# A change to a kernel

A Trainium2 kernel in raw Bass. Each change is traced through the code before it is run; then its result is given, and at the end why.

## The inputs

From the reference program:

~~~python
D_MODEL = 1024
BATCH = 1
SEQ = 256
DEPTH = 2
HEAD_DIM = 64
SWA_Q_HEADS = 8
SWA_KV_HEADS = 2
SWA_WINDOW = 128
SB_HEADS = 8
SB_Q_BLOCK = 128
MOBA_HEADS = 8
MOBA_BLOCK = 256
MOBA_TOPK = 3
MOBA_Q_CHUNK = 16
BRANCH_WIDTH = 512
N_BRANCHES = 3
D_FF = 2816
CONV_WIDTH = 3
ROPE_THETA = 10000.0
RMS_EPS = 1e-6
IN_SIZES = (
    SWA_Q_HEADS * HEAD_DIM, SWA_KV_HEADS * HEAD_DIM, SWA_KV_HEADS * HEAD_DIM,
    SB_HEADS * HEAD_DIM, SB_HEADS * HEAD_DIM, SB_HEADS * HEAD_DIM,
    MOBA_HEADS * HEAD_DIM, MOBA_HEADS * HEAD_DIM, MOBA_HEADS * HEAD_DIM,
    N_BRANCHES * D_MODEL,
)
D_IN = sum(IN_SIZES)
CHUNK = 64
Q_BLOCK = 128
ROPE_BASE = 10000.0
LN_EPS = 1e-5
NEG = -1e30
RET_HEADS = 4
RET_DIM = 64
RET_W = RET_HEADS * RET_DIM
MLA_HEADS = 8
MLA_NOPE = 64
MLA_ROPE = 32
MLA_V = 64
MLA_Q_RANK = 256
MLA_KV_RANK = 128
MLA_W = MLA_HEADS * MLA_V
MLSTM_HEADS = 4
MLSTM_DIM = 64
MLSTM_W = MLSTM_HEADS * MLSTM_DIM
MLSTM_CONV = 4
MIX_W = RET_W + MLA_W + MLSTM_W
TOP_K = 2
def setup_inputs(seed=0):
    out = dict(first_inputs(seed))
    for name, value in second_inputs(seed + 1).items():
        if name != "x":
            out[name + "_2"] = value
    return out
def setup_inputs(seed=0):
    import zlib
    import numpy as np
    out = dict(_drawn_inputs(seed))
    spreads = {}
    factors = {'norm_mix': 2.988,
     'sinks': 4.243,
     'conv_b': 4.336,
     'ret_gn_w_2': 27.938,
     'mla_q_norm_w_2': 8.0,
     'mla_kv_norm_w_2': 8.0,
     'mlstm_conv_b_2': 7.128,
     'mlstm_b_i_2': 24.879,
     'mlstm_gn_w_2': 32.802,
     'ln1_w_2': 3.454,
     'ln1_b_2': 3.196,
     'ln2_w_2': 3.613,
     'ln2_b_2': 3.276}
    for name, (base, spread) in spreads.items():
        noise = np.random.default_rng([zlib.crc32(name.encode()), seed]).standard_normal(out[name].shape)
        drawn = base * np.exp(spread * noise) if base else spread * noise
        out[name] = jnp.asarray(drawn.astype(out[name].dtype))
    for name, factor in factors.items():
        out[name] = (out[name] * factor).astype(out[name].dtype)
    return out
~~~

## The kernel

This version passes the check below. Parts that the changes do not touch are left out, as marked.

~~~python
import itertools
from contextlib import ExitStack, contextmanager
import numpy as np
import concourse.bass as bass
from concourse import mybir
F32 = mybir.dt.float32
F32R = mybir.dt.float32r
I32 = mybir.dt.int32
ALU = mybir.AluOpType
ACT = mybir.ActivationFunctionType
AX = mybir.AxisListType
P = 128
S = 256
TT = S // P
D = 1024
KT = D // P
DEPTH = 2
DH = 64
D_FF = 2816
# ... lines 20 to 26 left out
FF_SUBS = D_FF // 256
# ... lines 28 to 34 left out
class Waits:
# ... lines 36 to 39 left out
        self.chunk = 0
# ... lines 41 to 44 left out
    def next(self, sem, n=1):
        return self._count(sem.name, n, FREE_AT_START.get(sem.name, 0))
# ... lines 47 to 50 left out
    def skip(self, sem, n):
        self._count(sem.name, n, 0)
    def product_done(self, behind=0):
        return self.rings * RAW + (self.chunk - AHEAD - behind)
    @contextmanager
    def repeat(self, count, per, end=lambda: None):
        before, turns, chunk, rings = dict(self.passed), dict(self.turns), self.chunk, self.rings
        with self.engine.Fori(0, count) as i:
            for name, n in per.items():
                if name != "chunks":
                    self.turns[name] = i * n + turns.get(name, 0)
            if per.get("chunks"):
                self.rings = i * (per["chunks"] // RAW) + rings
            yield i
            found = {k: v - before.get(k, 0) for k, v in self.passed.items() if v != before.get(k, 0)}
            if self.chunk != chunk:
                found["chunks"] = self.chunk - chunk
            assert found == per, f"{self.engine.engine}: a turn waits for {found}, not {per}"
        self.passed, self.turns, self.chunk, self.rings = before, turns, chunk, rings
        for name, n in per.items():
            if name == "chunks":
                if type(count) is int:
                    self.chunk = chunk + count * n
                else:
                    self.rings = count * (n // RAW) + rings
            elif type(count) is int:
                self.passed[name] = before.get(name, 0) + count * n
            else:
                self.turns[name] = count * n + turns.get(name, 0)
    def take(self):
        c, self.chunk = self.chunk, self.chunk + 1
# ... lines 82 to 88 left out
SHARED_TABLES = [("ident", P), ("rot64", P), ("cos64", S), ("sin64", S)]
A_TABLES, A_COLS = table_columns(SHARED_TABLES + [
    ("band", S), ("causal", S), ("before01", 3 * P), ("before", 3 * P), ("tri", P), ("ones", P)])
B_TABLES, B_COLS = table_columns(SHARED_TABLES + [
# ... lines 93 to 103 left out
class Memory:
    def __init__(self, nc, ctx):
# ... lines 106 to 113 left out
        self.hT_hi = sb("hT_hi", [P, KT, S], F32R)
        self.hT_lo = sb("hT_lo", [P, KT, S], F32R)
        self.oT_hi = sb("oT_hi", [P, 12, S], F32R)
        self.oT_lo = sb("oT_lo", [P, 12, S], F32R)
# ... lines 118 to 120 left out
        self.probs = sb("probs", [P, 4, 384])
# ... lines 122 to 130 left out
        self.bank = [ctx.enter_context(nc.psum_tensor(f"bank{i}", [P, 512], F32))[:] for i in range(8)]
# ... lines 132 to 134 left out
        self.w_used = sem("w_used")
        self.to_act = [sem(f"to_act{i}") for i in range(8)]
        self.to_dve = [sem(f"to_dve{i}") for i in range(8)]
        self.free = [sem(f"bank_free{i}") for i in range(8)]
# ... lines 139 to 210 left out
        self.silu_done = sem("silu_done")
        self.hid = sem("hid")
        self.hid_hi = sem("hid_hi")
        self.hid_ready = sem("hid_ready")
# ... lines 215 to 218 left out
    def tab(self, tables, name, a=0, b=None):
        lo, hi = tables[name]
        return self.tables[:, lo + a:hi if b is None else lo + b]
class Engine:
    def __init__(self, nc, mem, engine, isa, before=None):
        self.nc, self.m, self.eng, self.isa = nc, mem, engine, isa
        self.w = before.w if before else Waits(engine)
class Tensor(Engine):
    def __init__(self, nc, mem, engine, isa, before=None):
        super().__init__(nc, mem, engine, isa, before)
        self.known = set()
        self.coming = {}
    def bank(self, b):
        if b in self.known:
            self.known.remove(b)
        else:
            self.eng.wait_ge(self.m.free[b], self.w.reuse(self.m.free[b]))
        return self.m.bank[b]
    def chunk(self):
        slot, _, number = self.w.take()
        self.eng.wait_ge(self.m.lo_ready, number + 1)
        return self.m.w_hi[:, slot, :], self.m.w_lo[:, slot, :]
# ... lines 241 to 245 left out
    def tile(self, x, k):
        if k in self.coming:
            self.eng.wait_ge(self.m.hT_ready, self.w.next(self.m.hT_ready, self.coming.pop(k)))
# ... lines 249 to 257 left out
    def rows(self, outs, w, width, x, kt, k0, total, col=0, n=512, opened=False, t0=0, ks=None):
        hi, lo = (a[:, 0:kt * width].rearrange("p (k c) -> p k c", k=kt) for a in w)
        for k in range(*(ks or (0, kt))):
            for t, out in enumerate(outs):
                xs = tuple(a[:, (t0 + t) * P:(t0 + t + 1) * P] for a in self.tile(x, k0 + k))
                last = self.three(out, xs,
                                  (hi[:, k, col:col + n], lo[:, k, col:col + n]),
                                  k0 + k == 0 and not opened, k0 + k == total - 1)
        return last
    def zero(self, b):
        bank, zeros = self.bank(b), self.m.zeros[:]
# ... lines 269 to 271 left out
    def used(self, last):
        last.then_inc(self.m.w_used, 1)
    def stay_warm(self, n=WARM):
        bank, zeros = self.bank(0), self.m.zeros[:]
# ... lines 276 to 279 left out
        bank, zeros = self.bank(0), self.m.zeros[:]
# ... lines 281 to 283 left out
    def turn_tokens(self, t, banks, ident):
        m = self.m
        self.eng.wait_ge(m.nat_ready, self.w.next(m.nat_ready))
        for j, b in enumerate(banks):
            bank = self.bank(b)
            for i in range(4):
                last = self.isa.transpose(bank[:, i * P:(i + 1) * P], m.x[:, t, (4 * j + i) * P:(4 * j + i + 1) * P], ident)
            last.then_inc(m.to_act[b], 1)
    def turn_half(self, src, half, banks, ident):
        for j, b in enumerate(banks):
# ... lines 294 to 299 left out
            last.then_inc(self.m.to_act[b], 1)
# ... lines 301 to 303 left out
        bank = self.bank(b)
# ... lines 305 to 308 left out
    def turn_rows(self, src, banks, ident, tiles=KT):
        for j, b in enumerate(banks):
# ... lines 311 to 315 left out
            last.then_inc(self.m.to_act[b], 1)
# ... lines 317 to 319 left out
        bank = self.bank(b)
        last = self.isa.matmul(bank[:, 0:n * S], rot, src, start=True, stop=True)
        last.then_inc(m.to_dve[b], 1)
    def scores(self, b, parts):
        bank = self.bank(b)
# ... lines 325 to 332 left out
        bank = self.bank(b)
# ... lines 334 to 395 left out
class Scalar(Engine):
    def settle(self):
        self.eng.drain()
    def split(self, n=1):
        m = self.m
        for _ in range(n):
            slot, loads, _ = self.w.take()
            self.eng.wait_ge(m.raw_full[slot], loads * 16)
            self.isa.copy(m.w_hi[:, slot, :], m.raw[:, slot, :]).then_inc(m.hi_ready, 1)
# ... lines 405 to 420 left out
    def high_turned(self, banks, hi, scales=None, tiles=range(KT)):
        m = self.m
        for j, b in enumerate(banks):
            self.eng.wait_ge(m.to_act[b], self.w.next(m.to_act[b]))
# ... lines 425 to 429 left out
    def turned_out(self, t, banks):
        m = self.m
        for j, b in enumerate(banks):
            self.eng.wait_ge(m.to_act[b], self.w.next(m.to_act[b]))
            self.isa.copy(m.nat[:, t, 512 * j:512 * j + 512], m.bank[b]).then_inc(m.free[b], 1)
            self.eng.drain().then_inc(m.hT_ready, 1)
    def high_tokens(self, t, banks):
        m = self.m
        for j, b in enumerate(banks):
            self.eng.wait_ge(m.to_act[b], self.w.next(m.to_act[b]))
# ... lines 440 to 459 left out
    def softmax_heads(self, tile0, sinks=False):
# ... lines 461 to 463 left out
        for h in range(8):
            self.eng.wait_ge(m.probs_turned, self.w.next(m.probs_turned))
            self.eng.wait_ge(m.weighed, self.w.reuse(m.weighed))
            self.isa.copy(m.probsT[:, h % 2, :], m.bank[4 + h % 2][:, 0:384]).then_inc(m.pt_ready, 1)
# ... lines 468 to 472 left out
    def oT_high(self, h, tile0, out=(6, 7)):
        m = self.m
        if h % 2:
            self.eng.wait_ge(m.weighed, self.w.next(m.weighed, 2))
            self.isa.copy(m.oT_hi[:, tile0 + h // 2, :], m.bank[out[(h // 2) % 2]][:, 0:S]).then_inc(m.act_hi, 1)
    def probs_out(self, h, bank):
# ... lines 479 to 481 left out
        self.isa.copy(m.probsT[:, h % 2, :], m.bank[bank][:, 0:384]).then_inc(m.pt_ready, 1)
class Vector(Engine):
    def settle(self):
        self.eng.drain()
    def split(self, n=1):
        m = self.m
        for _ in range(n):
            slot, _, number = self.w.take()
            self.eng.wait_ge(m.hi_ready, number + 1)
            self.isa.tensor_tensor(m.w_lo[:, slot, :], m.raw[:, slot, :], m.w_hi[:, slot, :].bitcast(F32),
                                   ALU.subtract).then_inc(m.lo_ready, 1)
    def low_half(self, half, banks, hi, lo, scales=None):
        self.low_turned(banks, hi, lo, scales, range(4 * half, 4 * half + 4))
    def low_turned(self, banks, hi, lo, scales=None, tiles=range(KT)):
# ... lines 496 to 509 left out
    def low_tokens(self, t, banks):
        m = self.m
        for j, b in enumerate(banks):
            self.eng.wait_ge(m.act_hi, self.w.next(m.act_hi))
            at = slice(4 * j, 4 * j + 4), slice(t * P, (t + 1) * P)
            self.isa.tensor_tensor(m.hT_lo[(slice(None), *at)], m.bank[b].rearrange("p (k c) -> p k c", k=4),
                                   m.hT_hi[(slice(None), *at)].bitcast(F32), ALU.subtract).then_inc(m.free[b], 1)
# ... lines 517 to 539 left out
    def turned_by_positions(self, b, tile, n, cos, sin, scratch):
# ... lines 541 to 552 left out
        self.isa.tensor_tensor(dst, dst, tmp, ALU.subtract).then_inc(m.roped, 1)
    def maxima(self, h, mask, first, banks=4):
# ... lines 555 to 612 left out
    def oT_low(self, pair, tile0, out=(6, 7)):
# ... lines 614 to 616 left out
        self.isa.tensor_tensor(m.oT_lo[:, tile0 + pair, :], m.bank[b][:, 0:S],
                               m.oT_hi[:, tile0 + pair, :].bitcast(F32), ALU.subtract).then_inc(m.free[b], 1)
# ... lines 619 to 625 left out
        for which in range(2):
# ... lines 627 to 674 left out
class TensorA(Tensor):
    def layer(self, layer):
        m, w = self.m, self.w
        ident = m.tab(A_TABLES, "ident")
# ... lines 679 to 711 left out
    def two_by_halves(self, banks, src, turn_banks, ident, roots=None):
        m = self.m
        hT, chunks = (m.hT_hi, m.hT_lo), []
        self.coming = dict.fromkeys((0, 2), 1)
        for i, bank in enumerate(banks):
            chunks.append(self.chunk())
            self.turned([bank[:, 0:S], bank[:, S:2 * S]], chunks[i], S, hT, KT, ks=(0, 4))
# ... lines 719 to 721 left out
        self.coming = dict.fromkeys((4, 6), 1)
        for i, (bank, c) in enumerate(zip(banks, chunks)):
            if i and roots is not None:
                self.spread_roots(roots, ident)
            self.used(self.turned([bank[:, 0:S], bank[:, S:2 * S]], c, S, hT, KT, ks=(4, KT)))
    def project_halves(self, ident):
        m = self.m
        merged = (m.oT_hi, m.oT_lo)
        for half in range(2):
            banks = [self.bank(4 + 2 * half), self.bank(5 + 2 * half)]
            for k0, kt in ((0, 4), (4, 2), (6, 2)):
                c = self.chunk()
                if half == 0 and k0 == 0:
                    self.coming = dict.fromkeys((0, 2), 1)
                    self.rows(banks, c, 512, merged, kt, k0, KT, ks=(0, 3))
                    self.eng.wait_ge(m.nat_ready, self.w.next(m.nat_ready))
                    self.turn_half(m.nat, 1, (2, 3), ident)
                    last = self.rows(banks, c, 512, merged, kt, k0, KT, ks=(3, 4))
                    self.coming = dict.fromkeys((4, 6), 1)
                else:
                    last = self.rows(banks, c, 512, merged, kt, k0, KT)
                self.used(last)
# ... lines 744 to 746 left out
    def down_a(self, j, turn=None, by_tokens=False):
        m = self.m
        p = j % 3
        self.eng.wait_ge(m.hid_ready, self.w.next(m.hid_ready))
# ... lines 751 to 753 left out
        c, total = self.chunk(), 2 if j == FF_SUBS - 1 else 3
        hid = (m.oT_hi[:, 2 * p:2 * p + 2, :], m.oT_lo[:, 2 * p:2 * p + 2, :])
        if by_tokens:
            for b, t, col in ((4, 0, 0), (6, 0, 512), (5, 1, 0), (7, 1, 512)):
                last = self.rows([m.bank[b]], c, D, hid, 2, 0, total, col=col, opened=True, t0=t)
                last.then_inc(*((m.w_used, 1) if b == 7 else (m.to_dve[b], 1)))
            return
        last = self.rows([m.bank[4], m.bank[5]], c, D, hid, 2, 0, total, opened=j > 0)
        if j == FF_SUBS - 1:
            last.then_inc(m.to_dve[4], 1)
        for k in range(2):
            last = self.rows([m.bank[6], m.bank[7]], c, D, hid, 2, 0, total, col=512, opened=j > 0, ks=(k, k + 1))
            if turn and k == 0:
                turn()
        self.used(last)
    def feed_forward_a(self, layer, ident):
# ... lines 770 to 773 left out
        for j in range(1, FF_SUBS):
            self.up(j % 2)
            if j >= 2:
                self.down_a(j - 2)
        self.down_a(FF_SUBS - 2)
        last = layer + 1 == DEPTH
        self.down_a(FF_SUBS - 1, None if last else next_layer, by_tokens=last)
    def inputs(self, job):
        m, hT = self.m, (self.m.hT_hi, self.m.hT_lo)
        kind, _, b = job
        if kind == "rows":
            banks = [self.bank(x) for x in b]
            for half in range(2):
                self.used(self.rows(banks, self.chunk(), 512, hT, 4, 4 * half, KT))
            return
        bank, c = self.bank(b), self.chunk()
        if kind == "turned":
            last = self.turned([bank[:, 0:S], bank[:, S:2 * S]], c, S, hT, KT)
        else:
            self.turned([bank[:, 0:S]], c, S, hT, KT)
            for t in range(TT):
                last = self.rows([bank[:, S + t * P:S + (t + 1) * P]], c, S, hT, KT, 0, KT, col=P, n=P, t0=t)
        self.used(last)
    def stick_beside_inputs(self):
        m = self.m
        def logits(h):
# ... lines 800 to 802 left out
            self.isa.matmul(bank[:, S:S + P], k[:, P:S], q[:, P:S], start=False, stop=False,
                            skip_group_check=True).then_inc(m.to_act[h % 4], 1)
        def sums(h):
            bank, lom = m.bank[h % 4], m.probs[:, h % 4, :]
            tri, ones = m.tab(A_TABLES, "tri"), m.tab(A_TABLES, "ones")
# ... lines 808 to 837 left out
    def unit(self, u, base=4):
        m = self.m
        gates = [self.bank(base), self.bank(base + 1)]
        for half in range(2):
            c = self.chunk()
            for part in range(2):
                last = self.rows(gates, c, 512, (m.hT_hi, m.hT_lo), 4, 4 * half, KT, ks=(2 * part, 2 * part + 2))
                if part:
                    self.used(last)
                yield
        outs = [self.bank(base + 2), self.bank(base + 3)]
        branch = tuple(a[:, 4 * (u // 2):4 * (u // 2) + 4, :] for a in (m.oT_hi, m.oT_lo))
        c = self.chunk()
        for part in range(2):
            last = self.rows(outs, c, 512, branch, 4, 0, 4, ks=(2 * part, 2 * part + 2))
            if part:
                self.used(last)
            yield
    def project(self, tiles, x=None):
        m = self.m
        acc = [self.bank(b) for b in (4, 5, 6, 7)]
        k0 = 0
        for kt in tiles:
            c = self.chunk()
            for half in range(2):
                last = self.rows(acc[2 * half:2 * half + 2], c, D, x or (m.hT_hi, m.hT_lo), kt, k0, KT, col=512 * half)
                if half == 0 and k0 + kt == KT:
# ... lines 865 to 873 stand in the diff
        m = self.m
        self.eng.wait_ge(m.hid_ready, self.w.next(m.hid_ready))
        c = self.chunk()
        hid = (m.oT_hi[:, 2 * p:2 * p + 2, :], m.oT_lo[:, 2 * p:2 * p + 2, :])
        total = 2 if last_step else 3
        if last_step:
            for b, t, col in ((4, 0, 0), (6, 0, 512), (5, 1, 0), (7, 1, 512)):
                last = self.rows([m.bank[b]], c, D, hid, 2, 0, total, col=col, opened=True, t0=t)
                last.then_inc(*((m.w_used, 1) if b == 7 else (m.to_dve[b], 1)))
            return
# ... lines 884 to 900 stand in the diff
        self.turned_half(0, (0, 1), m.hT_hi, m.cols(layer, NORM_MIX, 4))
        self.split(1)
        self.squares((0,))
        self.turned_half(1, (2, 3), m.hT_hi, m.cols(layer, NORM_MIX + 4, 4))
        self.squares((1,))
        self.split(7 if layer == 0 else 6)
        self.eng.wait_ge(m.rstd, w.next(m.rstd))
        self.inputs_out(STICK_IN[4])
        self.stick_beside_inputs(4)
        self.softmax_beside(0, True)
        self.softmax_beside(8)
        self.split(2)
        self.gates(1)
        self.split(2)
        self.turned_half(0, (0, 1), m.oT_hi)
        self.split(2)
        self.gates(1)
        self.turned_half(1, (2, 3), m.oT_hi)
        self.split(4)
        self.squares((0,))
        self.turned_half(0, (0, 1), m.hT_hi, m.cols(layer, NORM_FFN, 4))
        self.split(2)
        self.squares((1,))
        self.turned_half(1, (2, 3), m.hT_hi, m.cols(layer, NORM_FFN + 4, 4))
        self.eng.wait_ge(m.rstd, w.next(m.rstd))
        for j in range(FF_SUBS):
            self.split(1 if j in (1, 2) else 2)
            self.hidden(j % 3, 1)
        self.split(1)
    def turned_half(self, half, banks, hi, scales=None):
# ... lines 931 to 938 left out
    def inputs_out(self, job):
        m = self.m
        kind, tile, b = job
        self.eng.wait_ge(m.w_used, self.w.product_done())
# ... lines 943 to 950 left out
    def stick_beside_inputs(self, tile0):
        m = self.m
        def magnitude(h):
            if h >= 4:
                self.settle()
            self.eng.wait_ge(m.to_act[h % 4], self.w.next(m.to_act[h % 4]))
# ... lines 957 to 1028 left out
    def hidden(self, p, ahead=0):
        m = self.m
        self.eng.wait_ge(m.silu_in, self.w.next(m.silu_in))
        g = hidden_gate(m)
        self.isa.activation(g, g, ACT.Silu).then_inc(m.silu_done, 1)
        self.split(ahead)
        self.eng.wait_ge(m.hid, self.w.next(m.hid))
        self.isa.copy(m.oT_hi[:, 2 * p:2 * p + 2, :], hidden_value(m)).then_inc(m.hid_hi, 1)
# ... lines 1037 to 1042 left out
def hidden_gate(m):
    return m.probs[:, :, :].rearrange("p a b -> p (a b)")[:, 0:512]
def hidden_value(m):
    return m.probs[:, :, :].rearrange("p a b -> p (a b)")[:, 512:1024].rearrange("p (a b) -> p a b", a=2)
class VectorA(Vector):
    def layer(self, layer):
# ... lines 1049 to 1051 left out
        cos, sin = m.tab(A_TABLES, "cos64"), m.tab(A_TABLES, "sin64")
        if layer == 0:
            self.low_half(0, (0, 1), m.hT_hi, m.hT_lo, m.cols(layer, NORM_MIX, 4))
        self.split(1)
        self.low_half(1, (2, 3), m.hT_hi, m.hT_lo, m.cols(layer, NORM_MIX + 4, 4))
# ... lines 1057 to 1071 left out
        self.softmax_beside(0, m.tab(A_TABLES, "band"), sinks, (2, 3), None)
        self.softmax_beside(8, m.tab(A_TABLES, "causal"), None, (0, 1), 3)
# ... lines 1074 to 1113 left out
        last = self.isa.tensor_copy(m.roots(0), row)
# ... lines 1115 to 1119 left out
    def scaled_out(self, job, behind=0):
        m = self.m
        _, tile, b = job
        self.eng.wait_ge(m.w_used, self.w.product_done(behind))
# ... lines 1124 to 1132 left out
    def stick_beside_inputs(self, tile0, cos, sin):
        m = self.m
        neg = m.tab(A_TABLES, "before")
        def rope(job):
# ... lines 1137 to 1139 left out
            else:
                self.eng.wait_ge(m.w_used, RAW + self.layer_now * A_LAYER + STICK_CHUNKS + 1 + SOFTMAX_IN.index(job))
# ... lines 1142 to 1204 left out
    def gate_in(self, u, base=4, rows=0):
# ... lines 1206 to 1211 left out
        self.eng.wait_ge(m.w_used, self.w.product_done())
# ... lines 1213 to 1216 left out
    def weigh_rows(self, u, base=4):
        m = self.m
        half = u % 2
        self.eng.wait_ge(m.w_used, self.w.product_done())
# ... lines 1221 to 1229 left out
    def add_half(self, half, products=None):
# ... lines 1231 to 1233 left out
        else:
            self.eng.wait_ge(m.w_used, products)
# ... lines 1236 to 1255 left out
    def hidden(self, p, j, ahead=0):
        m = self.m
        gate = hidden_gate(m).rearrange("p (a b) -> p a b", a=2)
        value = hidden_value(m)
        s = j % 3
        for b, dst, half in ((2 * p, gate, 0), (2 * p + 1, value, 1)):
            self.split(half)
            self.settle()
            if j == 0 and half == 0:
                self.roots_out(2)
            self.eng.wait_ge(m.w_used, self.w.product_done())
            scaled = hidden_scaled(m)
            self.isa.tensor_tensor(by_parts(scaled), by_parts(m.bank[b][:]),
                                   m.roots(0).unsqueeze(1).to_broadcast([P, 2, S]), ALU.mult).then_inc(m.free[b], 1)
            self.settle()
            last = self.conv(scaled, dst, j * 16 + (CONV + 8 * half))
            if half == 0:
                last.then_inc(m.silu_in, 1)
            self.settle()
        self.eng.wait_ge(m.silu_done, self.w.next(m.silu_done))
        self.isa.tensor_tensor(value, value, gate, ALU.mult).then_inc(m.hid, 1)
        self.split(ahead)
        self.eng.wait_ge(m.hid_hi, self.w.next(m.hid_hi))
        self.isa.tensor_tensor(m.oT_lo[:, 2 * s:2 * s + 2, :], value, m.oT_hi[:, 2 * s:2 * s + 2, :].bitcast(F32),
                               ALU.subtract).then_inc(m.hid_ready, 1)
# ... lines 1281 to 1286 left out
START_BANKS, NORMED_BANKS = ((0, 1), (2, 3)), ((6, 7), (4, 5))
# ... lines 1288 to 1319 left out
def by_head(ap, h=4):
    return ap.rearrange("p (h d) -> p h d", h=h)
class TensorB(TensorA):
    def mixer(self):
        m, w = self.m, self.w
        ident = m.tab(B_TABLES, "ident")
        rot64, rot32 = m.tab(B_TABLES, "rot64"), m.tab(B_TABLES, "rot32")
        hT = (m.hT_hi, m.hT_lo)
# ... lines 1328 to 1331 left out
        banks = [self.bank(6)[:, 0:384], self.bank(7)[:, 0:384]]
        first, second = self.chunk(), self.chunk()
        self.coming = {0: 1, 4: 1}
# ... lines 1335 to 1337 left out
        self.coming = {0: 1, 4: 1}
        self.used(self.rows(banks[1:2], first, 384, hT, 4, 0, KT, n=384, t0=1))
        self.used(self.rows(banks[1:2], second, 384, hT, 4, 4, KT, n=384, t0=1))
        bank = self.bank(4)
# ... lines 1342 to 1362 left out
        self.used(self.rows([self.bank(1), self.bank(0)], c, D, ckv, 1, 0, 1, col=512))
# ... lines 1364 to 1371 left out
        bank = self.bank(b)
# ... lines 1373 to 1377 left out
    def latent_heads(self, ident):
        m, w = self.m, self.w
        hT = (m.hT_hi, m.hT_lo)
# ... lines 1381 to 1433 left out
    def states(self, ident):
        m, w = self.m, self.w
        hT = (m.hT_hi, m.hT_lo)
        def decays_in(h):
# ... lines 1438 to 1445 left out
            last.then_inc(m.to_act[M_BANKS[h]], 1)
        def products(acc, chunk, tiles, opened, tokens=range(TT), which=range(4)):
# ... lines 1448 to 1470 left out
        chunk = self.chunk()
# ... lines 1472 to 1474 left out
        self.used(products(acc[1], chunk, LATENT, False, which=(3,)))
        self.coming = dict.fromkeys((0, 6), 1)
# ... lines 1477 to 1492 left out
        banks = [self.bank(6), self.bank(7)]
# ... lines 1494 to 1503 left out
    def route(self):
# ... lines 1505 to 1520 left out
        after, counts = self.bank(3)[:, 0:N_EXP], self.bank(0)[:, 0:N_EXP]
        mm(after, ones, sel[0], start=True, stop=False, skip_group_check=True)
# ... lines 1523 to 1526 left out
        mm(after, below, sel[1], start=False, stop=True, skip_group_check=True).then_inc(m.placed, 1)
# ... lines 1528 to 1530 left out
        for j, b in enumerate((6, 7)):
            self.gather(1, j, m.bank[b]).then_inc(m.to_act[b], 1)
# ... lines 1533 to 1574 left out
    def turn_picks(self):
        m = self.m
        self.eng.wait_ge(m.picks_ready, self.w.next(m.picks_ready))
        bank = self.bank(3)
        for t in range(TT):
            last = self.isa.transpose(bank[:, t * P:(t + 1) * P], picks(m, t), m.tab(B_TABLES, "ident"))
        last.then_inc(m.to_act[3], 1)
# ... lines 1582 to 1591 left out
    def turn_unit_rows(self):
        m = self.m
        banks = [self.bank(b) for b in (6, 7)]
        self.eng.wait_ge(m.x_rows, self.w.next(m.x_rows, 16))
        for k in range(KT):
            last = self.isa.transpose(banks[k // 4][:, (k % 4) * P:(k % 4 + 1) * P], x_rows(m)[:, k * P:(k + 1) * P],
                                      m.tab(B_TABLES, "ident"))
            if k == 3:
                last.then_inc(m.to_act[6], 1)
        last.then_inc(m.to_act[7], 1)
    def rows_up(self, b):
        m = self.m
        bank = self.bank(b)
        for half in range(2):
            self.used(self.rows([bank], self.chunk(), 512, (m.hT_hi, m.hT_lo), 4, 4 * half, KT))
    def turn_hidden(self):
        m = self.m
        self.eng.wait_ge(m.h_rows, self.w.next(m.h_rows))
        bank = self.bank(2)
        for k in range(4):
            last = self.isa.transpose(bank[:, k * P:(k + 1) * P], h_rows(m)[:, k * P:(k + 1) * P],
                                      m.tab(B_TABLES, "ident"))
        last.then_inc(m.to_act[2], 1)
    def rows_down(self, step, between=None, behind=None, ends=None):
        m = self.m
        at = LAST_HIDDEN if step == EXP_STEPS - 1 else 0
        self.eng.wait_ge(m.hid_ready, self.w.next(m.hid_ready))
# ... lines 1619 to 1621 left out
        for c in range(2):
            if between and c:
                between()
            chunk = self.chunk()
            hid = tuple(a[:, at + 2 * c:at + 2 * c + 2, 0:P] for a in (m.oT_hi, m.oT_lo))
            for half in range(2):
                last = self.rows([m.bank[4 + half]], chunk, D, hid, 2, 0, 2 if step == EXP_STEPS - 1 and c else 3,
# ... lines 1629 to 1633 left out
            if ends is None or c == 0:
                self.used(last)
# ... lines 1636 to 1653 left out
class ScalarB(ScalarA):
    def mixer(self, layer):
# ... lines 1656 to 1662 left out
        self.eng.wait_ge(m.w_used, self.w.product_done())
# ... lines 1664 to 1673 left out
        self.eng.wait_ge(m.w_used, self.w.product_done())
# ... lines 1675 to 1679 left out
        self.eng.wait_ge(m.w_used, self.w.product_done())
        self.copy_out(5, [(b_tile(m, RQ, 2), m.bank[5])], m.kq_copied)
        self.eng.wait_ge(m.cols_b_loaded, 16)
        self.high_turned((2, 3), m.oT_hi, par[:, QKV_NORM:QKV_NORM + 3], (8, 9, 10))
        self.split(1)
        self.eng.wait_ge(m.w_used, self.w.product_done())
# ... lines 1686 to 1690 left out
        self.isa.activation(l, l, ACT.Exp, scale=-1.0)
        self.settle()
        self.isa.activation(l, l, ACT.Ln, bias=1.0).then_inc(m.l_ready, 1)
        self.split(1)
        self.eng.wait_ge(m.w_used, self.w.product_done())
# ... lines 1696 to 1698 left out
        self.eng.wait_ge(m.w_used, self.w.product_done())
# ... lines 1700 to 1723 left out
        self.eng.wait_ge(m.w_used, self.w.product_done())
        for t in range(TT):
            self.isa.activation(r_v(m, t), m.bank[4 + t][:, 0:S], ACT.Copy)
            self.isa.activation(v_aug(m, t)[:, :, 0:DH], by_head(m.bank[4 + t][:, S:2 * S]), ACT.Copy) \
# ... lines 1728 to 1732 left out
        w.skip(m.pairs_ready, 4)
# ... lines 1734 to 1737 left out
        for tile in (MQ, MK):
            self.eng.wait_ge(m.conv_in, w.next(m.conv_in))
            self.isa.activation(b_tile(m, tile, 2), b_tile(m, tile, 2), ACT.Silu).then_inc(m.conv_out, 1)
        self.split(1)
        for t in range(TT):
            self.eng.wait_ge(m.to_act[6 + t], w.next(m.to_act[6 + t]))
# ... lines 1744 to 1747 left out
        w.skip(m.pairs_ready, 2)
        self.split(1)
        self.eng.wait_ge(m.w_used, self.w.product_done())
        for t in range(TT):
            self.isa.activation(m.nat[:, t, 512:768], m.bank[4 + t][:, 0:S], ACT.Silu)
# ... lines 1753 to 1756 left out
        self.high_turned((4, 5), m.oT_hi, par[:, GN:GN + 4], OTHERS)
        self.split(2)
    def conv_rows_out(self, b, i):
        m = self.m
        self.eng.wait_ge(m.w_used, self.w.product_done())
        self.isa.activation(conv_rows(m, i), m.bank[b], ACT.Copy).then_inc(m.free[b], 1)
        self.eng.drain().then_inc(m.conv_raw, 1)
    def decays(self, h):
        m = self.m
        bank, e = M_BANKS[h], decays(m, h)
        self.eng.wait_ge(m.to_act[bank], self.w.next(m.to_act[bank]))
        for a, b, t in ((0, S, 0), (S, 384, 1)):
            last = self.isa.activation(e[:, a:b], m.bank[bank][:, a:b], ACT.Exp, scale=-1.0,
                                       bias=m.small[:, AT + 4 * t + h:AT + 4 * t + h + 1])
        last.then_inc(m.free[bank], 1)
        self.eng.drain().then_inc(m.decay_ready, 1)
    def feed_forward(self):
# ... lines 1774 to 1781 stand in the diff
    def hidden(self, p, ahead=0):
        m = self.m
        self.split(1)
        self.settle()
        self.eng.wait_ge(m.w_used, self.w.product_done())
        self.isa.activation(hidden_gate(m), m.bank[2 * p], ACT.Silu).then_inc(m.silu_done, 1)
        self.eng.drain().then_inc(m.free[2 * p], 1)
        self.split(1 + ahead)
        self.eng.wait_ge(m.hid, self.w.next(m.hid))
        self.isa.copy(m.oT_hi[:, 2 * p:2 * p + 2, :], hidden_value(m)).then_inc(m.hid_hi, 1)
    def experts(self):
        m, w = self.m, self.w
        for t in range(TT):
            self.turned_out(t, NORMED_BANKS[t])
# ... lines 1796 to 1802 left out
        self.eng.preload_act_table(ACT.Silu)
        with w.repeat(units, ACT_UNIT):
# ... lines 1805 to 1809 left out
            self.eng.wait_ge(m.w_used, self.w.product_done(1))
            self.eng.wait_ge(m.y_free, self.w.reuse(m.y_free))
            for half in range(2):
                self.isa.copy(y_rows(m)[:, 512 * half:512 * half + 512], m.bank[4 + half]) \
# ... lines 1814 to 1819 left out
        for half in range(2):
            self.eng.wait_ge(m.to_act[4 + half], self.w.next(m.to_act[4 + half]))
            self.isa.copy(y_rows(m)[:, 512 * half:512 * half + 512], m.bank[4 + half]).then_inc(m.y_last, 1)
# ... lines 1823 to 1836 left out
    def picks_out(self):
        m = self.m
        self.eng.wait_ge(m.to_act[3], self.w.next(m.to_act[3]))
        self.isa.copy(m.arena[:, 2 * P:4 * P], m.bank[3][:, 0:2 * P]).then_inc(m.free[3], 1)
        self.eng.drain().then_inc(m.picks_turned, 1)
    def gate_rows(self):
        m = self.m
        self.eng.wait_ge(m.h_rows, self.w.reuse(m.h_rows))
        self.eng.wait_ge(m.w_used, self.w.product_done())
        self.isa.activation(g_rows(m), m.bank[0], ACT.Silu).then_inc(m.silu_done, 1)
        self.eng.drain().then_inc(m.free[0], 1)
    def hidden_turned(self, at=0):
        m = self.m
        self.eng.wait_ge(m.to_act[2], self.w.next(m.to_act[2]))
        self.isa.copy(m.oT_hi[:, at:at + 4, 0:P], by_head(m.bank[2])).then_inc(m.hid_hi, 1)
    def gathered(self):
        m = self.m
        for j, b in enumerate((6, 7)):
            self.eng.wait_ge(m.to_act[b], self.w.next(m.to_act[b]))
            self.isa.copy(m.hT_hi[:, 4 * j:4 * j + 4, 0:P], by_head(m.bank[b])).then_inc(m.act_hi, 1)
def decays(m, h):
    return m.arena[:, B_EXP + (h % 2) * 512:B_EXP + (h % 2) * 512 + 384]
class VectorB(VectorA):
    def normed_start(self):
        m, w = self.m, self.w
        weights = a_tile(m, NORM_FINAL_ROW, 4)
        def summed(t):
            for half in range(2):
                b = FED[t][half]
                if b == 7:
                    self.eng.wait_ge(m.w_used, w.product_done(-1))
# ... lines 1868 to 1894 left out
    def mixer(self, layer):
# ... lines 1896 to 1899 left out
        cos64, sin64 = m.tab(B_TABLES, "cos64"), m.tab(B_TABLES, "sin64")
        cos32, sin32 = m.tab(B_TABLES, "cos32"), m.tab(B_TABLES, "sin32")
# ... lines 1902 to 1923 left out
        self.low_turned((2, 3), m.oT_hi, m.oT_lo, par[:, QKV_NORM:QKV_NORM + 3], (8, 9, 10))
# ... lines 1925 to 1930 left out
        blocks, scale = m.tab(B_TABLES, "blocks"), (DH + 32) ** -0.5
# ... lines 1932 to 1952 left out
        for h in range(4):
# ... lines 1954 to 1956 left out
            decay = m.tab(B_TABLES, "decay", h * S, (h + 1) * S)
# ... lines 1958 to 1961 left out
        ret_rows, cell_rows = ([by_head(m.nat[:, t, a:a + S]) for t in range(TT)] for a in (0, S))
# ... lines 1963 to 1970 left out
        out = [by_head(m.bank[6 + t][:, 0:4 * (DH + 1)]) for t in range(TT)]
# ... lines 1972 to 1987 left out
            self.isa.tensor_tensor(m.nat[:, t, S:2 * S], m.nat[:, t, S:2 * S], m.nat[:, t, 768:D], ALU.mult)
        self.settle()
        self.head_stats(cell_rows)
        for t in range(TT):
            self.isa.tensor_tensor(m.nat[:, t, 0:S], m.nat[:, t, 0:S], m.nat[:, t, 512:768], ALU.mult)
        self.head_norm(lambda t: cell_rows[t], S)
        self.eng.drain().then_inc(m.nat_ready, 1)
        self.split(1)
        self.low_turned((4, 5), m.oT_hi, m.oT_lo, par[:, GN:GN + 4], OTHERS)
        self.split(1)
        if layer:
            self.order_of_experts()
# ... lines 2000 to 2007 stand in the diff
        self.eng.wait_ge(m.conv_raw, self.w.next(m.conv_raw))
        self.conv4(conv_rows(m, i), b_tile(m, tile, 2), par[:, CONV4 + 5 * (tile - MQ):CONV4 + 5 * (tile - MQ) + 10])
    def scans(self):
        m, w = self.m, self.w
        r0, r1, r2, r3 = (gate_row(m, i) for i in range(4))
        self.isa.tensor_scalar(m.small[0:4, 11:12], m.small[0:4, 11:12], 0.0, None, ALU.mult)
        self.eng.wait_ge(m.l_ready, w.next(m.l_ready))
        self.isa.tensor_scalar(r0, r0, -1.0, 0.0, ALU.mult, ALU.max)
        self.settle()
        self.isa.tensor_tensor(r0, r0, r1, ALU.add)
        self.settle()
        one = m.tab(B_TABLES, "ones")[0:4, 0:1].to_broadcast([4, S])
# ... lines 2020 to 2025 left out
        self.isa.tensor_tensor(r0, r1, r3, ALU.subtract)
# ... lines 2027 to 2058 left out
    def head_norm(self, rows_of, col):
        m = self.m
        self.eng.wait_ge(m.rstd, self.w.next(m.rstd))
        for t in range(TT):
            for h in range(4):
                i = 4 * t + h
                self.isa.tensor_scalar(m.nat[:, t, col + h * DH:col + (h + 1) * DH], rows_of(t)[:, h, :],
                                       m.small[:, MV + 2 * i:MV + 2 * i + 1], m.small[:, RSTD8 + i:RSTD8 + i + 1],
                                       ALU.subtract, ALU.mult)
        self.settle()
    def normed_by_tokens(self, at, loaded, banks, other_tokens, products, low_banks):
# ... lines 2070 to 2083 left out
        def centered(t):
            self.isa.scalar_tensor_tensor(m.x[:, t, :], m.x[:, t, :], m.small[:, MV + 2 * t:MV + 2 * t + 1],
                                          m.arena[:, at:at + D], ALU.subtract, ALU.mult)
# ... lines 2087 to 2095 left out
        var_of(0)
        self.eng.wait_ge(loaded, w.next(loaded, 16))
        centered(0)
        other_tokens()
        summed(1, 0)
        finished(0)
        self.eng.wait_ge(m.w_used, RAW + products)
        summed(1, 1)
        var_of(1)
        if low_banks:
            self.low_tokens(0, low_banks)
        centered(1)
# ... lines 2108 to 2115 stand in the diff
                              w.chunk - AHEAD + 1, START_BANKS[0])
    def hidden(self, p, ahead=0):
        m = self.m
        self.split(2)
        self.settle()
        self.eng.wait_ge(m.silu_done, self.w.next(m.silu_done))
        self.eng.wait_ge(m.w_used, self.w.product_done())
        self.isa.tensor_tensor(hidden_value(m), hidden_gate(m).rearrange("p (a b) -> p a b", a=2),
                               by_head(m.bank[2 * p + 1], 2), ALU.mult).then_inc(m.hid, 1)
        self.split(ahead)
        self.eng.wait_ge(m.hid_hi, self.w.next(m.hid_hi))
        self.isa.tensor_tensor(m.oT_lo[:, 2 * p:2 * p + 2, :], hidden_value(m), m.oT_hi[:, 2 * p:2 * p + 2, :].bitcast(F32),
                               ALU.subtract).then_inc(m.hid_ready, 1)
        self.eng.drain().then_inc(m.free[2 * p + 1], 1)
    def order_of_experts(self):
        m = self.m
        slots = m.tab(B_TABLES, "slots")
# ... lines 2133 to 2139 left out
        after, better, greater = (expert_pairs(m, i) for i in range(3))
# ... lines 2141 to 2158 left out
    def placed(self, t):
# ... lines 2160 to 2164 left out
        self.isa.scalar_tensor_tensor(picks(m, t), m.tab(B_TABLES, "slots"), 1.0, place[:, 0:1].to_broadcast([P, P]),
# ... lines 2166 to 2168 left out
    def route(self):
# ... lines 2170 to 2174 left out
        slots = m.tab(B_TABLES, "slots")
# ... lines 2176 to 2189 left out
        one = m.tab(B_TABLES, "ones")[:, 0:8]
# ... lines 2191 to 2212 left out
        tt(d, vals[:, 2:4], vals[:, 0:2], ALU.subtract).then_inc(m.d_ready, 1)
    def rows_of_tokens(self):
# ... lines 2215 to 2218 left out
        slots = m.tab(B_TABLES, "slots")
        eights = m.arena[:, ROUTE + 256:ROUTE + 384]
        start, further, rows = eights[:, 0:8], eights[:, 8:16], eights[:, 16:32]
# ... lines 2222 to 2229 left out
        tt(further, further, start, ALU.subtract)
# ... lines 2231 to 2262 left out
    def gathered(self):
        m = self.m
        for j, b in enumerate((6, 7)):
            self.eng.wait_ge(m.act_hi, self.w.next(m.act_hi))
            self.isa.tensor_tensor(m.hT_lo[:, 4 * j:4 * j + 4, 0:P], by_head(m.bank[b]),
                                   m.hT_hi[:, 4 * j:4 * j + 4, 0:P].bitcast(F32), ALU.subtract).then_inc(m.free[b], 1)
        self.eng.drain().then_inc(m.x_here, 1)
    def hidden_rows(self):
        m = self.m
        self.settle()
        self.eng.wait_ge(m.silu_done, self.w.next(m.silu_done))
        self.eng.wait_ge(m.w_used, self.w.product_done())
        self.isa.tensor_tensor(h_rows(m), g_rows(m), m.bank[1], ALU.mult).then_inc(m.h_rows, 1)
        self.eng.drain().then_inc(m.free[1], 1)
    def hidden_turned(self, at=0):
        m = self.m
        self.eng.wait_ge(m.hid_hi, self.w.next(m.hid_hi))
        self.isa.tensor_tensor(m.oT_lo[:, at:at + 4, 0:P], by_head(m.bank[2]), m.oT_hi[:, at:at + 4, 0:P].bitcast(F32),
                               ALU.subtract).then_inc(m.hid_ready, 1)
        self.eng.drain().then_inc(m.free[2], 1)
    def experts(self):
# ... lines 2284 to 2289 left out
        with w.repeat(units, DVE_UNIT):
# ... lines 2291 to 2373 left out
PE_FFN_TURN = {
    "reuse bank_free0": 1, "reuse bank_free1": 1, "reuse bank_free2": 1, "reuse bank_free3": 1,
    "hid_ready": 2, "chunks": 6}
ACT_SWIGLU_TURN = {"hid": 2, "chunks": 6}
DVE_SWIGLU_TURN = {"silu_done": 2, "hid_hi": 2, "chunks": 6}
# ... lines 2379 to 2385 left out
def program(nc, inp, out):
    with ExitStack() as ctx:
# ... lines 2388 to 2390 left out
        def _(sp):
# ... lines 2392 to 2394 left out
            def load(chunk):
                raw, _, number = w.take()
                sp.wait_ge(m.w_used, number + 1)
# ... lines 2398 to 2431 left out
        def _(pool):
# ... lines 2433 to 2436 left out
            for sem in [m.hi_ready, m.lo_ready, m.w_used, m.probs_turned, m.weighed, m.h_rows, m.x_turned, m.y_free] + m.free:
# ... lines 2438 to 2454 left out
            pool.dma_start(m.all_cols[:, 0:DEPTH * B_PARAMS], inp["cols_b"]).then_inc(m.cols_b_loaded, 16)
# ... lines 2456 to 2541 left out
    before = i[:, None] < i[None, :]
# ... lines 2543 to 2545 left out
        ident=np.eye(P), rot64=exchange(DH // 2), cos64=cos, sin64=signed(sin, DH // 2),
        band=np.concatenate([window, causal], 1), causal=np.concatenate([0 * one, causal], 1),
        before01=np.concatenate([before, one, before], 1),
        before=np.concatenate([np.where(before, 0.0, NEG), 0 * one, np.where(before, 0.0, NEG)], 1),
# ... lines 2550 to 2556 left out
def layer_chunks_a(w_in, w_branch, w_out, w_up, w_down):
# ... lines 2558 to 2564 left out
    def rows(w, k=512):
        out.extend(chunk_of(w[a:a + k]) for a in range(0, w.shape[0], k))
# ... lines 2567 to 2579 left out
    def up(j):
        turned(w_up[:, j * S:(j + 1) * S])
        turned(w_up[:, D_FF + j * S:D_FF + (j + 1) * S])
# ... lines 2583 to 2599 left out
    before = i[:, None] < i[None, :]
# ... lines 2601 to 2615 left out
    rows = CH // n
# ... lines 2617 to 2630 left out
    def rows(w, k=512):
        out.extend(chunk_of(w[a:a + k]) for a in range(0, w.shape[0], k))
# ... lines 2633 to 2656 left out
def laid_out(a):
    layers = range(DEPTH)
    chunks = []
# ... lines 2660 to 2696 left out
~~~

## The check

Each version is built for the chip and then run in the instruction-level simulator with its race detector on. The run must end, and the outputs must be finite and agree with the reference within bounds. A version can fail by a data race, a semaphore race, a deadlock, NaN or inf, wrong values, a read of memory that it has not written, or a refusal by the build. The simulator fills memory that was never written with NaN and refuses most reads of bytes that still belong to an earlier tile.

## Change 1, to the kernel above

~~~diff
--- before.py
+++ after.py
@@ -865,9 +865,11 @@
                     last.then_inc(m.to_dve[4], 1)
             self.used(last)
             k0 += kt
-    def up(self, p):
+    def up(self, p, between=lambda: None):
         m = self.m
         for b in (2 * p, 2 * p + 1):
+            if b % 2:
+                between()
             bank = self.bank(b)
             self.used(self.turned([bank[:, 0:S], bank[:, S:2 * S]], self.chunk(), S, (m.hT_hi, m.hT_lo), KT))
     def down(self, p, last_step=False):
@@ -884,17 +886,38 @@
         self.rows([m.bank[4], m.bank[5]], c, D, hid, 2, 0, total, opened=True)
         self.used(self.rows([m.bank[6], m.bank[7]], c, D, hid, 2, 0, total, col=512, opened=True))
     def feed_forward(self):
+        m, ident = self.m, self.m.tab(B_TABLES, "ident")
+        self.turn_tokens(0, NORMED_BANKS[0], ident)
+        chunks, hT = [self.chunk(), self.chunk()], (m.hT_hi, m.hT_lo)
+        banks = [self.bank(b) for b in range(2)]
         for t in range(TT):
-            self.turn_tokens(t, NORMED_BANKS[t], self.m.tab(B_TABLES, "ident"))
-        self.coming = {0: 3, 4: 1}
-        self.up(0)
+            self.coming = {0: 1, 4: 1}
+            for i in range(2):
+                last = self.rows([banks[i][:, t * S:(t + 1) * S]], chunks[i], S, hT, KT, 0, KT, n=S, t0=t)
+                if t:
+                    self.used(last)
+                elif i == 0:
+                    self.turn_tokens(1, NORMED_BANKS[1], ident)
         for b in (4, 5, 6, 7):
             self.zero(b)
-        with self.w.repeat((FF_SUBS - 1) // 2, PE_FFN_TURN):
+        self.up(1, lambda: self.turn_first_hidden(ident))
+        self.down(0)
+        self.up(0)
+        self.down(1)
+        with self.w.repeat((FF_SUBS - 3) // 2, PE_FFN_TURN):
             for p in (1, 0):
                 self.up(p)
                 self.down(1 - p)
         self.down(0, last_step=True)
+    def turn_first_hidden(self, ident):
+        m = self.m
+        self.eng.wait_ge(m.hid, self.w.next(m.hid))
+        bank = self.bank(0)
+        for t in range(TT):
+            for f in range(2):
+                last = self.isa.transpose(bank[:, f * S + t * P:f * S + (t + 1) * P],
+                                          hidden_value(m)[:, t, f * P:(f + 1) * P], ident)
+        last.then_inc(m.to_act[0], 1)
 class ScalarA(Scalar):
     def layer(self, layer):
         m, w = self.m, self.w
@@ -1774,8 +1797,18 @@
         m, w = self.m, self.w
         for t in range(TT):
             self.high_tokens(t, NORMED_BANKS[t])
-        self.hidden(0)
-        with w.repeat((FF_SUBS - 1) // 2, ACT_SWIGLU_TURN):
+        self.split(1)
+        self.settle()
+        self.eng.wait_ge(m.w_used, self.w.product_done())
+        self.isa.activation(hidden_gate(m), m.bank[0], ACT.Silu).then_inc(m.silu_done, 1)
+        self.eng.drain().then_inc(m.free[0], 1)
+        self.split(1)
+        w.skip(m.hid, 1)
+        self.eng.wait_ge(m.to_act[0], w.next(m.to_act[0]))
+        self.isa.copy(m.oT_hi[:, 0:2, :], by_head(m.bank[0], 2)).then_inc(m.hid_hi, 1)
+        self.hidden(1, 1)
+        self.hidden(0, 1)
+        with w.repeat((FF_SUBS - 3) // 2, ACT_SWIGLU_TURN):
             for p in (1, 0):
                 self.hidden(p, 1)
         self.split(1)
@@ -2000,8 +2033,9 @@
         self.normed_by_tokens(LN1, m.rows_loaded, MIXED, lambda: self.eng.wait_ge(m.w_used, self.w.product_done(-1)),
                               w.chunk - AHEAD + 2, None if layer else NORMED_BANKS[0])
         if layer == 0:
+            self.split(1)
             self.low_tokens(1, NORMED_BANKS[1])
-            self.split(2)
+            self.split(1)
     def convolved(self, i, tile, par):
         m = self.m
         self.settle()
@@ -2108,8 +2142,20 @@
         finished(1)
     def feed_forward(self):
         m, w = self.m, self.w
-        self.hidden(0)
-        with w.repeat((FF_SUBS - 1) // 2, DVE_SWIGLU_TURN):
+        self.split(2)
+        self.settle()
+        self.eng.wait_ge(m.silu_done, w.next(m.silu_done))
+        self.eng.wait_ge(m.w_used, w.product_done())
+        self.isa.tensor_tensor(hidden_value(m), hidden_gate(m).rearrange("p (a b) -> p a b", a=2), by_head(m.bank[1], 2),
+                               ALU.mult).then_inc(m.hid, 1)
+        self.eng.drain().then_inc(m.free[1], 1)
+        self.eng.wait_ge(m.hid_hi, w.next(m.hid_hi))
+        self.isa.tensor_tensor(m.oT_lo[:, 0:2, :], by_head(m.bank[0], 2), m.oT_hi[:, 0:2, :].bitcast(F32), ALU.subtract) \
+            .then_inc(m.hid_ready, 1)
+        self.eng.drain().then_inc(m.free[0], 1)
+        self.hidden(1, 1)
+        self.hidden(0, 1)
+        with w.repeat((FF_SUBS - 3) // 2, DVE_SWIGLU_TURN):
             for p in (1, 0):
                 self.hidden(p, 1)
         self.normed_by_tokens(LN2, m.rows2_loaded, FED, lambda: self.eng.wait_ge(m.to_dve[5], w.next(m.to_dve[5])),
~~~

### Trace

1. The hunks, in order.
 - `TensorA.up` gains `between`, called before the odd bank.
 - `TensorB.feed_forward`: token turn 0, two chunks held, `rows` into banks 0 and 1 by token half, token turn 1 in between; banks 4–7 zeroed; `up(1, ...)`, `down(0)`, `up(0)`, `down(1)`; the loop shrinks to `(FF_SUBS - 3) // 2`. `turn_first_hidden` transposes `hidden_value` into bank 0 and increments `to_act[0]`.
 - `ScalarB.feed_forward`: the first hidden is unrolled; `hid` is skipped, `to_act[0]` awaited, `oT_hi[:, 0:2]` copied from bank 0.
 - `VectorB` layer-0 tail: one `split` moves ahead of `low_tokens(1, ...)`.
 - `VectorB.feed_forward`: the first hidden is unrolled, with `oT_lo` from bank 0 and two `free` increments.

2. Trip counts. `FF_SUBS = 2816 // 256 = 11`. Before: hidden(0), five turns of (1, 0), so 11 hiddens. After: one unrolled, two explicit, four turns of two: 1+2+8 = 11. PE before: up 1+10, down 10+1. After: the first product, up(1), up(0), then eight, so 11; downs 2+8+1 = 11. Parity: the loop begins `up(1)`, `down(0)`, where down(0) needs hidden 2, which is p=0. The counts close.

3. Layout of the first product. `up` used `turned`, giving features on partitions and tokens on columns. The new call writes `banks[i][:, t*S:(t+1)*S]` with `rows(..., S, hT, KT, 0, KT, n=S, t0=t)`: partitions are 128 tokens, columns 256 features, one 256-column block per t. `KT*S = 2048` columns of the chunk, the same `(k c)` reading as in `inputs` (`S, hT, KT, 0, KT, col=P, n=P`). Gate and value are elementwise in the same layout: `hidden_gate` is [P, 512], `hidden_value` is [P, 2, 256], indexed (t, f). `turn_first_hidden` reads `hidden_value(m)[:, t, f*P:(f+1)*P]`, tokens by features, and writes `bank[:, f*S + t*P ...]`, features by tokens with f outermost. `by_head(m.bank[0], 2)` gives [P, 2, 256] matching `oT_hi[:, 0:2, :]` as (f, token). The values agree with what `down(0)` consumes.

4. PSUM accumulate flags. For i=0, t=0 the first matmul has `k0 + k == 0 and not opened`, so start; it clears written-bits across bank 0. For t=1 the start again clears the bank's bits, but half t=0 is by then complete and nothing accumulates into it later; data remain. By the Trainium skill's PSUM page, `first_mm` clears bits and not data. The second group starts after the first ends on both banks. Closed.

5. The waits on `hT_ready`. Before, `coming = {0: 3, 4: 1}` consumed four increments: two tokens times two bank groups. Now each t has {0: 1, 4: 1}, consumed at i=0: two per t, four in all. The producer for token 0 must be the low parts in order: `low_tokens(t, ...)` handles j=0 for tiles 0–3, then j=1. Its printed lines end with `.then_inc(m.free[b], 1)`; lines that raise `hT_ready` are at 517 on, unseen; the old 3 then 1 is consistent with one per j. Token order: low_tokens(0) occurs within `normed_by_tokens`, before low_tokens(1). For t=0 the waits reach counts 1 and 2, for t=1 counts 3 and 4. This is consistent, and `tile(x, k)` pops `coming` at k=0 and k=4.

6. Does PE starve? Is there a cycle when chunks are taken before token 0's tile? `self.chunk()` twice waits for `lo_ready` of two chunks, produced by Vector `split`. Vector order before: low_tokens(0) in `normed_by_tokens`, then low_tokens(1), then split(2). PE now waits for both chunks before i=0, and only after i=0, t=0 does it run `turn_tokens(1)`, which feeds Scalar `high_tokens(1)` and Vector `low_tokens(1)`. Vector now has: `split(1)`, `low_tokens(1)`, `split(1)`. `low_tokens(1)` waits for `act_hi` of token 1, which needs `to_act` of `NORMED_BANKS[1]`, which PE raises only after passing both chunk waits. So whether the second chunk's low part is done earlier decides this.

7. Which chunks are these? Vector splits are ahead of PE by AHEAD: `product_done` is `self.chunk - AHEAD - behind`, and AHEAD is among the left-out lines. In feed_forward Vector after the tail runs `split(2)`, then waits `product_done()` for bank 1, the second product. If c0 is Vector's count at the end of the mixer tail, the wait is for c0+2-AHEAD products, which must be the index of the second `up` chunk plus one. Let u be the number of chunks used before the first up chunk: u+2 = c0+2-AHEAD, so c0 = u+AHEAD. So at the end of the tail Vector has split AHEAD chunks beyond u, the tail's two splits among them. Before `low_tokens(1)` it has split u+AHEAD-1 (new), against u+AHEAD-2 (old). PE needs u+2. So AHEAD ≥ 3 suffices; with AHEAD = 2 it stops.

8. Evidence for AHEAD. The author moved one split ahead, which fits AHEAD = 3: u+2 are split, exactly PE's need. Other evidence: `VectorA.stick_beside_inputs` and `normed_by_tokens` pass `w.chunk - AHEAD + 2`. Old last step: `w.chunk - AHEAD + 1`. In VectorA, product waits: `hidden` does split(0)/split(1) with the product awaited between, and RAW slots recycle by `w_used`. With RAW slots and AHEAD = 3, a slot must hold chunks u..u+2; two are held by PE unreleased while Vector needs only raw loads already issued. `project_halves` and `two_by_halves` hold several chunks at once in the passing code. No printed line sets AHEAD below 3.

9. Scalar's split count. After `self.split(2)` at the mixer's end, `high_tokens` 0 and 1 run, then `split(1)`, `product_done()` for bank 0: product u+1. So Scalar entering has u+1+AHEAD-1 = u+AHEAD chunks split before `high_tokens`. High parts are well ahead. Its loads of slots need `w_used` of chunk u+AHEAD-RAW, earlier than u if RAW > AHEAD. Closed.

10. Vector's moved split: it needs `hi_ready` for chunk u+AHEAD-1, and overwrites `w_lo` in that slot; the slot's earlier user is guarded through raw load on `w_used`. Scalar does that high part before `high_tokens(0)`. No new cycle.

11. Splits in the first hidden. Scalar: 1 then 1, old `split(1)`, `split(1+0)`. Vector 2, the same. `hidden(1,1)`: two plus one = 3 per hidden, while a turn has 6 for two. PE: 2 up plus 1 down. Equal. At Vector's `product_done` for the first hidden, u+2 products: bank 1's `used` comes at t=1, i=1. Scalar's u+1 comes at t=1, i=0. Both releases happen only when whole banks are complete. PE before that needs nothing of them. Closed.

12. Bank frees. Bank 0: Scalar's drain frees it after Silu; PE's `turn_first_hidden` takes `self.bank(0)` within `up(1)` after bank 2's product, waiting for that; Vector frees it again after `oT_lo`. `up(0)` then waits for the second free. PE takes bank 0 twice and gets two frees. Bank 1: one take, one free. Within the loop `reuse bank_free0: 1` per turn is unchanged. Between take and use of `bank(0)` Scalar copies then Vector reads after `hid_hi`, ordered, so no collision.

13. Semaphore sequence on `hid`. PE waits `next(m.hid)` = +1 while Scalar skips 1; Vector's next `hid` increment, hidden(1), needs bank 3, which PE computes after its wait on `hid` has passed. So PE cannot see a later increment first. PE's counter on `hid` in other phases: its only use here is one wait, and FFN-A uses raise `hid` eleven times per earlier layer. PE's `w.next` returns `_count`; PE never waited on `hid` in layer A's printed lines, so its passed count could lag if A and B share `hid` counts without reset. `TensorB` receives `before.w`, and Scalar's `next(m.hid)` in A advances Scalar only.

14. Does a lag exist? In A, `m.hid` is raised by `VectorA.hidden`, `FF_SUBS` = 11 per layer A. `Vector`, `Scalar` both use the shared `m.hid`, and ScalarB continues with ScalarA's `w` through `before`. The order of layers is A first: `layer == 0` in VectorB's tail, with FFN (SwiGLU) at layer 0 and experts at layer 1. VectorA takes `layer` too with DEPTH = 2. `TensorA.feed_forward_a` lists `next_layer` for layer 0 and `last = layer + 1 == DEPTH`; `normed_start` follows with FED. So both A layers run first, raising `hid` 22 times before B's first. PE's count, unless a left-out line skips, would be 1: the wait `hid >= 1` is met at once.

15. Is there a PE skip in left-out lines? In A, PE waits `hid_ready`, which is separate. Lines 770–773 and 751–753 are left out; the old PE code had no reason to count `hid`, and the diff shows no `skip` added for PE. `skip` does exist and the diff uses it for Scalar only. With no count, `turn_first_hidden` would wait for 1 while the semaphore stands at 22.

16. What then orders the transposes? Before them PE waits `bank(0)`, freed by Scalar after the Silu. `hidden_value` is written by Vector after `silu_done` and bank 1's product. PE's bank 0 wait orders it behind Silu, not behind Vector's multiply. The read of `hidden_value` (probs columns 512:1024) would race with Vector's write, unless the semaphores are reset between programs or `next` bases on a total. `Waits` internals `_count` are left out; `passed` per engine is keyed by name, `FREE_AT_START` aside. The printed `passed`/`turns` logic counts only the engine's own waits.

17. Could semaphores be distinct? `m.hid` in `VectorA.hidden` and `VectorB.feed_forward` is one name on one Memory, unless A and B are separate programs. Evidence of one run: `RAW + self.layer_now * A_LAYER`, `TensorB` with `before`, `w.skip`, and `Engine.__init__(..., before=None)` taking `before.w`. A Memory per part is not shown. A clearing step at the join would show as reset waits; `w.product_done` continues across. So the lag stands on the printed lines, tempered by unseen ones.

18. Forecast. Loop counts, layout, frees and splits close. The weakest point is PE's first wait on `hid`, whose own count starts at zero after 22 increments by the A layers; the transposes would then read `hidden_value` unordered with Vector's multiply. A data race is forecast, with doubt over left-out lines that might account for `hid`.

Verdict before the run: it fails with a data race (chance of passing: 40 in 100).

### Result

The version failed with a data race.

~~~text
RaceCondition: Single-core race (core 0)
READ(probs) without proper synchronization with prior op WRITE(probs) which is DVE instruction #1317, but this READ is only synchronized with DVE instructions through #1314.
Prior Instruction I-5376 : DVE TensorTensor wait:S[w_used]>=169 out=[dt.float32@probs_set+512:[[1536, 128], [1, 512]]] in=[dt.float32@probs_set:[[1536, 128], [1, 512]], dt.float32@bank1_set:[[512, 128], [1, 512]]] op=AluOpType.mult  update:S[hid]++1
Current Instruction I-13568 :  PE Matmult wait:S[bank_free0]>=54 out=[dt.float32@bank0_set:[[512, 128], [1, 128]]] in=[dt.float32@tables_set:[[3200, 128], [1, 128]], dt.float32@probs_set+512:[[1536, 128], [1, 128]]] start_tensor_calc=True stop_tensor_calc=True is_transpose=True tile_size=(128, 128) tile_position=(0, 0) 
~~~

## Trying a fix

Step 16 found it, on the count lag of steps 14 and 15: the PE read of `probs` at +512 carries only `bank_free0>=54`, with DVE covered through #1314, not multiply #1317. Bank 1's free follows that multiply, and PE already counts it; `known` keeps it single.

~~~diff
--- before.py
+++ after.py
@@ -912,5 +912,6 @@
     def turn_first_hidden(self, ident):
         m = self.m
-        self.eng.wait_ge(m.hid, self.w.next(m.hid))
+        self.bank(1)
+        self.known.add(1)
         bank = self.bank(0)
         for t in range(TT):
~~~

Vector increments `free[1]` from a drain behind the multiply, so PE's transposes now follow #1317. Adding 1 to `known` makes `up(0)` reuse that one wait, leaving the bank 1 total unchanged. Scalar reaches the next Silu through `to_act[0]`, hence also behind the multiply. No cycle appears, since Vector frees bank 1 before awaiting `hid_hi`. What remains is a second fault hidden behind this one, such as an unseen `to_act[0]` count. Chance of passing: 86 in 100.

The patched version passed the check.

The run confirms that bank 1's free orders the transposes behind the multiply and that one entry in `known` keeps the bank's count; it does not test the count of 22, which the patch no longer needs, and the patched version was not run on a chip. The patch cures the fault. It makes PE wait for the drain behind the multiply instead of the multiply's own `hid` increment. The helper `skip`, which the diff uses for Scalar's `hid`, suggests another mend: to bring PE's own count past the earlier increments.

## Why change 1 failed

The deciding rule is from the code: a wait for at least a count is met by any increments, so a wait meant for one later increment must ask for a number that includes the earlier ones. PE's wait on `hid` is its first on the printed lines, and the A layers had already raised `hid`, so the wait could pass before the multiply. The parent had no transpose there; Scalar's own `hid` wait guarded its read, with a count advanced by its waits in the earlier layers. A chip can be harmed: the Trainium skill's architecture page says engines run in parallel and synchronize only through semaphores. The bank 2 product delays the read without ordering it.

The trace in hindsight. Steps 14 to 16 decided it. The race report bears out the early wait that steps 15 to 17 left in doubt; the patched version passes without using that count, so it does not itself confirm the number 22.

Step 8 is false twice. "`VectorA.stick_beside_inputs` and `normed_by_tokens` pass `w.chunk - AHEAD + 2`": VectorB's call to `normed_by_tokens` passes it, and `stick_beside_inputs` prints `RAW + self.layer_now * A_LAYER`. "`project_halves` and `two_by_halves` hold several chunks at once": `project_halves` takes one and releases it with `self.used(last)`.

Step 1 names `TensorB.feed_forward`, but the diff changes that method in `TensorA`, ahead of `class ScalarA(Scalar)`; `TensorB` inherits it.

Steps 5, 7 and 8 rested on left-out lines; the patched version's pass settles that no deadlock follows there.

To carry over. When a change gives an engine its first wait on a semaphore that earlier phases already raised, compare that engine's own count with all earlier increments, and check what the other waits before the read really order.
